# A change to a kernel

A Trainium2 kernel in raw Bass. Each change is traced through the code before it is run; then its result is given, and at the end why.

## The inputs

From the reference program:

~~~python
D_MODEL = 1024
BATCH = 1
SEQ = 256
DEPTH = 1
DEC_BATCH = 8
DEC_SEQ = 8
PAST_LEN = 2048
PAGE_SIZE = 128
MIX_WIDTH = D_MODEL
ATTN_WIDTH = MIX_WIDTH // 2
CONV_CH = MIX_WIDTH - ATTN_WIDTH
N_HEADS = 8
HEAD_DIM = ATTN_WIDTH // N_HEADS
MOBA_BLOCK = 256
MOBA_TOPK = 3
Q_CHUNK = 32
CONV_K = 31
GN_GROUPS = 8
D_FF = ((8 * D_MODEL // 3 + 255) // 256) * 256
DEEPNORM_ALPHA = (2.0 * DEPTH) ** 0.25
DEEPNORM_BETA = (8.0 * DEPTH) ** -0.25
LN_EPS = 1e-5
NEG_INF = -1e30
kernel_name = 'hymba_moba_conformer_macaron_decoder_step'
_drawn_inputs = setup_inputs
def setup_inputs(seed: int = 0) -> dict:
    key = jax.random.key(seed)
    ks = jax.random.split(key, 32)
    n_pages = PAST_LEN // PAGE_SIZE
    n_pool = (DEC_BATCH * n_pages * 5) // 4
    f32 = jnp.float32
    def nrm(k, shape, s):
        return jax.random.normal(k, shape, f32) * s
    w_in = nrm(ks[8], (DEPTH, D_MODEL, 3 * ATTN_WIDTH + 2 * CONV_CH), D_MODEL ** -0.5)
    w_in = w_in.at[:, :, 2 * ATTN_WIDTH:3 * ATTN_WIDTH].multiply(DEEPNORM_BETA)
    page_table = jax.random.permutation(ks[5], n_pool)[:DEC_BATCH * n_pages].reshape(DEC_BATCH, n_pages).astype(jnp.int32)
    return {
        'x_prompt': nrm(ks[0], (BATCH, SEQ, D_MODEL), 1.0),
        'x_sample': nrm(ks[1], (DEC_BATCH, DEC_SEQ, D_MODEL), 1.0),
        'cache_k': nrm(ks[2], (DEPTH, n_pool, N_HEADS, PAGE_SIZE, HEAD_DIM), 1.0),
        'cache_v': nrm(ks[3], (DEPTH, n_pool, N_HEADS, PAGE_SIZE, HEAD_DIM), 1.0),
        'state_conv': nrm(ks[4], (DEPTH, DEC_BATCH, CONV_K - 1, CONV_CH), 1.0),
        'page_table': page_table,
        'c_prompt': nrm(ks[6], (BATCH, D_MODEL), 1.0),
        'c_sample': nrm(ks[7], (DEC_BATCH, D_MODEL), 1.0),
        'w_ada': nrm(ks[9], (DEPTH, D_MODEL, 9 * D_MODEL), D_MODEL ** -0.5),
        'b_ada': nrm(ks[10], (DEPTH, 9 * D_MODEL), 0.02),
        'ffn1_wg': nrm(ks[11], (DEPTH, D_MODEL, D_FF), D_MODEL ** -0.5),
        'ffn1_wu': nrm(ks[12], (DEPTH, D_MODEL, D_FF), D_MODEL ** -0.5),
        'ffn1_wd': nrm(ks[13], (DEPTH, D_FF, D_MODEL), D_FF ** -0.5 * DEEPNORM_BETA),
        'w_in': w_in,
        'w_dw': nrm(ks[14], (DEPTH, CONV_K, CONV_CH), CONV_K ** -0.5),
        'b_dw': nrm(ks[15], (DEPTH, CONV_CH), 0.02),
        'gn_g': 1.0 + nrm(ks[16], (DEPTH, CONV_CH), 0.05),
        'gn_b': nrm(ks[17], (DEPTH, CONV_CH), 0.02),
        'beta_attn': 1.0 + nrm(ks[18], (DEPTH, ATTN_WIDTH), 0.05),
        'beta_conv': 1.0 + nrm(ks[19], (DEPTH, CONV_CH), 0.05),
        'w_out': nrm(ks[20], (DEPTH, MIX_WIDTH, D_MODEL), MIX_WIDTH ** -0.5 * DEEPNORM_BETA),
        'ffn2_wg': nrm(ks[21], (DEPTH, D_MODEL, D_FF), D_MODEL ** -0.5),
        'ffn2_wu': nrm(ks[22], (DEPTH, D_MODEL, D_FF), D_MODEL ** -0.5),
        'ffn2_wd': nrm(ks[23], (DEPTH, D_FF, D_MODEL), D_FF ** -0.5 * DEEPNORM_BETA),
        'ln_g': 1.0 + nrm(ks[24], (DEPTH, 3, D_MODEL), 0.05),
        'ln_b': nrm(ks[25], (DEPTH, 3, D_MODEL), 0.02),
    }
def setup_inputs(seed=0):
    import zlib
    import numpy as np
    out = dict(_drawn_inputs(seed))
    spreads = {}
    factors = {'b_dw': 8.0, 'gn_g': 7.606, 'gn_b': 22.089, 'beta_attn': 64.0, 'beta_conv': 8.0}
    for name, (base, spread) in spreads.items():
        noise = np.random.default_rng([zlib.crc32(name.encode()), seed]).standard_normal(out[name].shape)
        drawn = base * np.exp(spread * noise) if base else spread * noise
        out[name] = __import__('jax').numpy.asarray(drawn.astype(out[name].dtype))
    for name, factor in factors.items():
        out[name] = (out[name] * factor).astype(out[name].dtype)
    return out
~~~

## The kernel

This version passes the check below. Parts that the changes do not touch are left out, as marked.

~~~python
from contextlib import ExitStack
import numpy as np
import concourse.bass as bass
from concourse import mybir
F32 = mybir.dt.float32
F32R = mybir.dt.float32r
I32 = mybir.dt.int32
U32 = mybir.dt.uint32
ALU = mybir.AluOpType
ACT = mybir.ActivationFunctionType
AX = mybir.AxisListType.X
P = 128
D = 1024
NCH = D // P
SEQ = 256
DB, DT = 8, 8
NS = DB * DT
T = SEQ + NS
NH, HD = 8, 64
AW = NH * HD
NHP = AW // P
CC = 512
NCC = CC // P
TAPS = 31
ST = TAPS - 1
PAST, PAGE, BLK = 2048, 128, 256
NPG = PAST // PAGE
NBLK = PAST // BLK
NPOOL = 160
# ... lines 30 to 34 left out
UC = 256
RING = 4
UMAX = NCH * UC
CB = ST + SEQ + DB * (ST + DT)
SB = ST + DT
QPITCH = P + DT
QB = 64 + P + DT + NHP * 2 * QPITCH
C_ID, C_LN, C_GN, C_REL, C_SEL = 0, P, 2 * P, 3 * P, 6 * P
# ... lines 43 to 58 left out
    for at, q0, keys in ((0, 0, P), (P, P, 2 * P)):
# ... lines 60 to 77 left out
ADA, UP1, DN1, WIN, WOUT, UP2, DN2 = (0, 0, 14), (14, 14, 44), (58, 58, 12), (70, 70, 10), (80, 144, 4), (84, 148, 22), (106, 170, 12)
KV0, KVN = 80, 64
ADAN = 9 * D // UC
# ... lines 81 to 84 left out
    before = KV0 // RING
# ... lines 86 to 94 left out
def build(nc, i, o):
    es = ExitStack()
    with es:
        def sb(name, shape, dt=F32, stack=es):
            return stack.enter_context(nc.sbuf_tensor(name, shape, dt))
        def sem(name):
            return es.enter_context(nc.semaphore(name))
        bank = es.enter_context(nc.psum_tensor("bank", [P, 8, 512], F32))
        con = sb("con", [P, C_N])
        xT = sb("xT", [P, NCH, T])
        yT = sb("yT", [P, NCH, T])
        mh = sb("mh", [P, NCH, T], F32R)
        ml = sb("ml", [P, NCH, T], F32R)
        adaT = sb("adaT", [P, 72, 9])
        raw = sb("raw", [P, RING, UMAX])
# ... lines 110 to 116 left out
        pages = sb("pages", [1, DB * NPG], I32)
        tmp = sb("tmp", [P, 4, T])
# ... lines 119 to 122 left out
        with ExitStack() as scope:
            xrow = sb("xrow", [P, 3, D], F32, scope)
            prow = sb("prow", [P, 4, P], F32, scope)
        with ExitStack() as scope:
            yrow = sb("yrow", [P, 3, D], F32, scope)
        with ExitStack() as scope:
# ... lines 129 to 137 left out
            vtok = sb("vtok", [P, 2, AW], F32, scope)
            vsam = sb("vsam", [NS, AW], F32, scope)
# ... lines 140 to 143 left out
            gidf = sb("gidf", [P, 2, 8], F32, scope)
            hit = sb("hit", [P, 2, 8, 3], F32, scope)
            ebase = sb("ebase", [P, 2, 8], F32, scope)
            bmax = sb("bmax", [P, 2, 9], F32, scope)
            nmax = sb("nmax", [P, 2], F32, scope)
# ... lines 149 to 162 stand in the diff
        ktok = pT[:, 1024:2048].rearrange("p (g c) -> p g c", g=2)
        csam = tmp[:, :, :].rearrange("p a t -> p (a t)")[0:NS, 2 * T:2 * T + CC]
        tmp2 = tmp[:, 2:4, :].rearrange("p a t -> p (a t)")
# ... lines 166 to 170 left out
        ident = con[:, C_ID:C_ID + P]
        lnones = con[:, C_LN:C_LN + P]
        gnones = con[:, C_GN:C_GN + P]
        ld_c, c_t = sem("ld_c"), sem("c_t")
        ld_con, ld_par, ld_x, ld_pages, ld_state = sem("ld_con"), sem("ld_par"), sem("ld_x"), sem("ld_pages"), sem("ld_state")
        raw_in = [sem(f"raw_in{k}") for k in range(RING)]
        w_hi, w_lo, w_used = sem("w_hi"), sem("w_lo"), sem("w_used")
        par_t, x_t, c_silu, c_hi, c_lo, par_ready, x_in = (sem(n) for n in ("par_t", "x_t", "c_silu", "c_hi", "c_lo", "par_ready", "x_in"))
        ada_row, ada_t, ada_out = (sem(n) for n in ("ada_row", "ada_t", "ada_out"))
        m_ready, mh_ready, ml_ready, ax_ready, y_ready = (sem(n) for n in ("m_ready", "mh_ready", "ml_ready", "ax_ready", "y_ready"))
# ... lines 181 to 191 left out
        tok_t, tok_out, st_t, st_in, gl_t, gl_out = (sem(n) for n in ("tok_t", "tok_out", "st_t", "st_in", "gl_t", "gl_out"))
        pad_ready, conv_ready = sem("pad_ready"), sem("conv_ready")
        ps_mm, ps_ready, pmax_ready, pexp, pp_ready, pp_t, pp_out, pv_mm, pv_out = (
# ... lines 195 to 199 left out
        kt_ready, kt_hi, kt_lo, k_used, s_evac, own_ready, eb_ready, ex_ready, p_ready, pt_ready, pt_evac, v_used, av_evac = (
# ... lines 201 to 203 left out
        gm_mm, gc_ready, gq_ready, gv_mm, gs_ready, gx_ready, gy_ready = (
            sem(n) for n in ("gm_mm", "gc_ready", "gq_ready", "gv_mm", "gs_ready", "gx_ready", "gy_ready"))
        out_t, out_row, stored = sem("out_t"), sem("out_row"), sem("stored")
# ... lines 207 to 212 stand in the diff
            if ffn == 0:
                with eng.Fori(0, 3) as g:
                    for n in range(3):
                        body(1 + 3 * g + n, 1 + n)
            else:
                with eng.Fori(0, 4) as g:
                    body(1 + 2 * g, 1)
                    body(2 + 2 * g, 2)
                body(9, 9)
# ... lines 222 to 227 stand in the diff
            def slot_of(phase, u):
                return (phase[1] + u) % RING
            def load(phase, u, src, size, wait, turns=0):
                if wait is not None:
                    sp.wait_ge(*wait)
                k = slot_of(phase, u)
                sp.dma_start(raw[:, k, 0:size].rearrange("p (k c) -> p k c", c=UC), src).then_inc(raw_in[k], 16)
# ... lines 235 to 263 left out
            for u, b in enumerate(WIN_ORDER):
                load(WIN, u, cols(i["w_in"], slice(UC * b, UC * b + UC)), NCH * UC, w_free(WIN, u))
            sp.wait_ge(w_used, DN1[0] + DN1[2])
# ... lines 267 to 282 stand in the diff
                        wait = (kt_ready, 16 * j + 2 * (k - RING) + 2)
                    elif j_is_1:
# ... lines 285 to 299 stand in the diff
            load_down(DN2, 1)
            for tt in range(3):
                n = P if tt < 2 else NS
                sp.wait_ge(out_row, 2 * tt + 2)
                dst = o["y_prompt"][0, P * tt:P * tt + P, :] if tt < 2 else o["y_sample"].rearrange("b t f -> (b t) f")
                sp.dma_start(dst, yrow[0:n, tt, :]).then_inc(stored, 16)
            sp.wait_ge(stored, 16 * (1 + 3))
            sp.wait_ge(stored_early, 16 * N_EARLY)
        @block.gpsimd
        def _(pool):
# ... lines 310 to 324 left out
            for c in range(NCC):
                acc = yT[:, NCC + c, :]
                sam = cbuf[:, c, ST + SEQ:CB].rearrange("p (b k) -> p b k", b=DB)
                for k in range(TAPS):
# ... lines 329 to 334 left out
                    if k:
                        pool.wait_ge(pool_step, steps)
                        last = k == TAPS - 1
# ... lines 338 to 342 left out
        def _(act):
# ... lines 344 to 357 left out
            for n, name in enumerate(("b_dw", "gn_g", "gn_b", "beta_attn", "beta_conv")):
                act.dma_start(prow[4 * n:4 * n + 4, 1, :], i[name].rearrange("o (r f) -> (o r) f", f=P)).then_inc(ld_par, 16)
            act.dma_start(prow[0:TAPS * NCC, 2, :], i["w_dw"].rearrange("o k (r f) -> (o k r) f", f=P)).then_inc(ld_par, 16)
# ... lines 361 to 363 left out
            act.copy(chl[:, :, 0:9].rearrange("p k r -> p r k"), cT[:, :].rearrange("p (r k) -> p r k", r=9)).then_inc(c_hi, 1)
            for u in range(3):
                hi(ADA, u)
            def ada_rows(a, a_, used):
                act.wait_ge(w_used, used)
# ... lines 369 to 374 stand in the diff
                    hi(ADA, u + 3)
                else:
                    hi(UP1, u + 3 - ADA[2])
                if u == X_AT:
                    for n in range(6):
                        act.wait_ge(x_t, n + 1)
                        tt, half = n // 2, n % 2
# ... lines 382 to 391 stand in the diff
                def body(pair, pair_):
                    more = per * (pair - pair_)
# ... lines 394 to 429 left out
            def norm(n):
                for q in range(4):
# ... lines 432 to 434 left out
                    act.activation(tmp[:, 2 * (q % 2):2 * (q % 2) + 2, :], yT[:, 2 * q:2 * q + 2, :], ACT.Square).then_inc(sq_ready, 1)
                act.wait_ge(var_ready, n + 1)
                act.activation(tmp[:, 0, :], bank[:, 1, 0:T], ACT.Sqrt, bias=con[:, C_EPS:C_EPS + 1]).then_inc(std_ready, 1)
                for q in range(NCH):
                    act.wait_ge(xn_ready, 4 * n + q // 2 + 1)
                    act.activation(xT[:, q, :], yT[:, q, :], ACT.Identity, scale=par1[:, 72 + 8 * n + q:73 + 8 * n + q],
                                   bias=par1[:, 96 + 8 * n + q:97 + 8 * n + q]).then_inc(x_ready, 1)
                    if n < 2 and q >= 1:
                        act.wait_ge(m_ready, 8 * (1 + 2 * n) + q)
                        act.copy(mh[:, q - 1, :], yT[:, q - 1, :]).then_inc(mh_ready, 1)
# ... lines 445 to 451 stand in the diff
            for u, b in enumerate(WIN_ORDER):
                for cc in range(2):
# ... lines 454 to 456 left out
                    if c >= 16:
                        act.activation(yT[:, c - 16, :], src, ACT.Sigmoid).then_inc(sig_ready, 1)
                    elif c < 4:
                        act.mul(uT[:, c, :], src, HD ** -0.5).then_inc(u_out, 1)
                    elif c < 12:
                        act.copy(uT[:, c, :], src).then_inc(u_out, 1)
# ... lines 463 to 474 left out
            act.copy(gsam.rearrange("p c (b t) -> p c b t", b=DB),
                     cbuf[:, :, ST + SEQ:CB].rearrange("p c (b k) -> p c b k", b=DB)[:, :, :, ST:SB]).then_inc(gs_copy, 1)
            act.wait_ge(gl_t, 1)
            act.copy(cout, bank[0:ST, 6, :]).then_inc(gl_out, 1)
            act.wait_ge(gl_t, 2)
            act.copy(csam, bank[0:NS, 7, :]).then_inc(gl_out, 1)
            act.wait_ge(u_out, 12)
            act.wait_ge(q_zero, 4)
            act.copy(khn, uT[:, 4:8, SEQ:T])
            act.copy(qh, uT[:, 0:NHP, SEQ:T]).then_inc(qs_hi, 1)
            act.wait_ge(qs_hi, 1)
# ... lines 486 to 521 stand in the diff
                elif b2:
                    act.wait_ge(own_ready, 2 * j + 1)
                else:
                    act.wait_ge(own_ready, 2 * j)
                for r in range(2):
                    for e in range(2):
                        at = 64 * r + QPITCH * e
                        ins = act.copy(qbh[64 * r:64 * r + 64, at:at + NHP * 2 * QPITCH].rearrange("p (m c) -> p m c", m=NHP)[:, :, 0:DT],
# ... lines 530 to 535 stand in the diff
                         bank[:, 7, 0:NS].rearrange("p (b m t) -> p m b t", b=2, m=NHP)).then_inc(av_evac, 1)
            def pair_body(j, first=False, last=False):
                for k in range(8):
                    for hf in range(2):
                        act.wait_ge(kt_ready, 16 * j + 2 * k + hf + 1)
# ... lines 541 to 554 stand in the diff
                act.wait_ge(pt_ready, 5 * j + 5)
                act.copy(po[:, :], bank[0:NS, 6, 0:2 * P]).then_inc(pt_evac, 1)
                if not first:
                    attn_out(j - 1)
            act.wait_ge(stored_early, 16 * N_EARLY)
            pair_body(0, first=True)
            with act.Fori(1, 3) as j:
                pair_body(j)
            pair_body(3, last=True)
# ... lines 564 to 569 stand in the diff
            for c in range(NCC):
                act.wait_ge(gx_ready, c + 1)
                act.activation(tmp[:, c, :], yT[:, NCC + c, :], ACT.Silu, scale=par2[:, 4 + c:5 + c], bias=par2[:, 8 + c:9 + c]).then_inc(gy_ready, 1)
            for n, c in enumerate(MIX_ORDER):
                act.wait_ge(m_ready, 16 + n + 1)
# ... lines 575 to 583 stand in the diff
                else:
                    hi(UP2, u - 2)
# ... lines 586 to 589 left out
            for n in range(6):
# ... lines 591 to 593 left out
                act.copy(yrow[0:w, tt, 512 * half:512 * half + 512], bank[0:w, 2 + n, :]).then_inc(out_row, 1)
        @block.vector
        def _(dve):
            step = [0]
            def link(ins):
                ins.then_inc(dve_step, 1)
                step[0] = step[0] + 1
                dve.wait_ge(dve_step, step[0])
            def lo(phase, u, size=NCH * UC, more=0):
                k = (phase[1] + u) % RING
                dve.wait_ge(w_hi, phase[0] + u + 1 + more)
                dve.tensor_tensor(wlo[:, slot_w(phase, u), 0:size], raw[:, k, 0:size], whi[:, slot_w(phase, u), 0:size].bitcast(F32),
                                  ALU.subtract).then_inc(w_lo, 1)
            def lo_down(phase, u):
                lo(phase, u, DN_CHUNKS[u % 3] * UC)
# ... lines 609 to 614 stand in the diff
            dve.tensor_copy(dwT[:, :], bank[:, 1, 256:380]).then_inc(par_ready, 1)
# ... lines 616 to 623 stand in the diff
                                  par1[:, bass.ds(2 * a, 2)].unsqueeze(2).to_broadcast([P, 2, 9]), ALU.add).then_inc(ada_out, 1)
# ... lines 625 to 646 stand in the diff
                link(dve.tensor_tensor(samples(y), samples(x), per_seq(sc), ALU.mult))
                dve.tensor_tensor(samples(y), samples(y), per_seq(sh), ALU.add).then_inc(m_ready, 1)
            def low(n, count):
                dve.wait_ge(mh_ready, count)
                dve.tensor_tensor(ml[:, n, :], yT[:, n, :], mh[:, n, :].bitcast(F32), ALU.subtract).then_inc(ml_ready, 1)
            def add_residual(sub, n, src, ready):
# ... lines 653 to 656 left out
                dve.tensor_tensor(samples(yT[:, n, :]), samples(yT[:, n, :]), samples(xT[:, n, :]), ALU.add).then_inc(y_ready, 1)
# ... lines 658 to 705 left out
            def norm(n):
                dve.wait_ge(mean_ready, n + 1)
                dve.wait_ge(y_ready, 8 * (n + 1))
                for q in range(4):
                    y = yT[:, 2 * q:2 * q + 2, :]
                    dve.tensor_tensor(y, y, bank[:, 0:1, 0:T].to_broadcast([P, 2, T]), ALU.subtract).then_inc(yc_ready, 1)
# ... lines 712 to 714 left out
                def scale(q):
                    y = yT[:, 2 * q:2 * q + 2, :]
                    dve.tensor_tensor(y, y, tmp[:, 1:2, :].to_broadcast([P, 2, T]), ALU.mult).then_inc(xn_ready, 1)
                scale(0)
                for q in range(NCH):
                    if q % 2 == 0 and q < 6:
# ... lines 721 to 737 stand in the diff
            half_gate(2)
            down(0, DN1, WIN, 0)
            norm(0)
            for u, b in enumerate(WIN_ORDER):
                if u + 3 < WIN[2]:
                    lo(WIN, u + 3)
                if u in (2, 3):
                    for cc in range(2):
# ... lines 746 to 749 left out
                        dve.tensor_tensor(cbuf[:, c, ST:ST + SEQ], src[:, 0:SEQ], yT[:, c, 0:SEQ], ALU.mult)
                        dve.tensor_tensor(cbuf[:, c, ST + SEQ:CB].rearrange("p (b k) -> p b k", b=DB)[:, :, ST:SB],
# ... lines 752 to 774 stand in the diff
            dve.wait_ge(qs_lo, 1)
            dve.wait_ge(ko_hi, 1)
# ... lines 777 to 779 left out
            def q_low(j, b2, first=False):
# ... lines 781 to 783 left out
                for r in range(2):
                    for e in range(2):
                        at = 64 * r + QPITCH * e
# ... lines 787 to 789 left out
            def score_chunk(j, g):
# ... lines 791 to 793 left out
                sc = s[:, b2, P * n:P * n + 512].rearrange("p (n k) -> p n k", n=4)
# ... lines 795 to 799 left out
            def attn_rows(j):
                for b2 in range(2):
                    dve.wait_ge(acc_ready, 2 * j + b2 + 1)
                    for g in range(4):
                        rr = slice(32 * g, 32 * g + 32)
                        acc = bank[rr, 2 * b2 + g % 2, :].rearrange("p (h r d) -> p h r d", h=4, r=2)[:, :, g // 2, :]
                        ins = dve.tensor_tensor(ahead[rr, b2], acc, con[rr, C_HEAD:C_HEAD + 4].unsqueeze(2).to_broadcast([32, 4, HD]), ALU.mult)
                    link(ins)
                    dve.tensor_reduce(arow[:, b2, :], ahead[:, b2].rearrange("p h d -> p d h"), AX, ALU.add).then_inc(arow_ready, 1)
            def pair_body(j, first=False, last=False):
# ... lines 810 to 847 left out
                for b2 in range(2):
                    sc = s[:, b2, 0:PAST // 2].rearrange("p (n k) -> p n k", n=NBLK)
# ... lines 850 to 870 left out
            for c in range(NCC):
                dve.wait_ge(gm_mm, c + 1)
                y = yT[:, NCC + c, :]
                dve.tensor_tensor(y, y, bank[:, 4 + c, 0:T], ALU.subtract).then_inc(gc_ready, 1)
            for c in range(NCC):
# ... lines 876 to 878 left out
                dve.tensor_tensor(y, y, tmp[:, c, :], ALU.mult).then_inc(gx_ready, 1)
            for c in range(NCC):
                dve.wait_ge(gy_ready, c + 1)
                dve.tensor_scalar(yT[:, NCC + c, :], tmp[:, c, :], par2[:, 16 + c:17 + c], None, ALU.mult).then_inc(m_ready, 1)
# ... lines 883 to 891 stand in the diff
                dve.tensor_scalar(yT[:, c, :], yT[:, c, :], par2[:, 12 + c:13 + c], None, ALU.mult).then_inc(m_ready, 1)
                if c:
                    low(c - 1, 16 + NCC + c)
            low(NHP - 1, 24)
# ... lines 896 to 908 left out
        @block.tensor
        def _(pe):
# ... lines 911 to 920 stand in the diff
                for n in range(6):
                    tt, half = n // 2, n % 2
                    w = P if tt < 2 else NS
                    if n >= 4:
                        pe.wait_ge(x_in, n - 3)
# ... lines 926 to 928 left out
            def ada_turn(a, a_):
                pe.wait_ge(ada_row, a + 1)
                if a_ >= 2:
                    pe.wait_ge(ada_out, a - 1)
                for cc in range(2):
                    ins = pe.matmul(bank[:, 6 + a_ % 2, 9 * cc:9 * cc + 9], rows[:, a_ % 2, P * cc:P * cc + P], con[0:18, C_SEL:C_SEL + 9],
                                    start=True, stop=True)
                ins.then_inc(ada_t, 1)
            def ada_product(a, a_, slot, ready):
# ... lines 938 to 940 left out
                for kk in range(NCH):
                    for x, w in enumerate((whi, wlo)):
                        ins = pe.matmul(bank[0:18, 4 + a_ % 2, 0:UC], chl[:, kk, :], w[:, slot, UC * kk:UC * kk + UC],
                                        start=(kk == 0 and x == 0), stop=(kk == NCH - 1 and x == 1))
                ins.then_inc(w_used, 1)
# ... lines 946 to 951 stand in the diff
                    turn_x()
            def product(b, slot, cc, parts, start=True, stop=True, ready=None):
                for n, (kk, h_, l_) in enumerate(parts):
                    if ready is not None:
# ... lines 956 to 963 left out
            def up(ffn, phase, ml0):
                gr, sr, ur, hr = g_ready[ffn], silu_ready[ffn], u_ready[ffn], h_ready[ffn]
                per = stride(ffn)
                def body(pair, pair_):
                    for x in range(2):
# ... lines 969 to 978 left out
                        if ffn == 0:
                            ada_product(ADA[2] + 2 * pair + x, ADA[2] + 2 * pair_ + x, slot_w(phase, u_ + 1), phase[0] + u + 2)
                up_pairs(pe, ffn, body)
                if ffn == 0:
# ... lines 983 to 992 stand in the diff
                            pe.wait_ge(y_ready, n0 + 2 * (nb - 2) + cc + 1)
                        ready = (lambda n: pe.wait_ge(hlr, 8 * third + n + 1)) if nb == 0 and cc == 0 else None
# ... lines 995 to 1048 left out
            def prompt_qk(h):
                r = slice(64 * (h % 2), 64 * (h % 2) + 64)
                if h >= 2:
                    pe.wait_ge(ps_ready, h - 1)
                q, k = uT[r, h // 2, :], uT[r, 4 + h // 2, :]
                pe.matmul(bank[:, h % 2, 0:P], q[:, 0:P], k[:, 0:P], start=True, stop=True)
                pe.matmul(bank[:, h % 2, P:3 * P], q[:, P:2 * P], k[:, 0:2 * P], start=True, stop=True).then_inc(ps_mm, 1)
            def prompt_turn(h):
                pe.wait_ge(pp_ready, h + 1)
# ... lines 1058 to 1064 stand in the diff
                if h >= 4:
                    pe.wait_ge(pv_out, h // 2 - 1)
                r = slice(64 * (h % 2), 64 * (h % 2) + 64)
                b = 4 + h // 2 % 2
                v = [vtok[:, n, HD * h:HD * h + HD] for n in range(2)]
                p_ = ppT[:, h % 2, :]
                pe.matmul(bank[r, b, 0:P], v[0], p_[:, 0:P], start=True, stop=True)
                pe.matmul(bank[r, b, P:2 * P], v[0], p_[:, P:2 * P], start=True, stop=False)
                pe.matmul(bank[r, b, P:2 * P], v[1], p_[:, 2 * P:3 * P], start=False, stop=True).then_inc(pv_mm, 1)
# ... lines 1074 to 1084 stand in the diff
                if hf == 0 and k % 4 == 0:
                    pe.wait_ge(q_lo, 2 * j + b2 + 1)
                if hf == 0 and k % 2 == 0 and not (first and g < 2):
# ... lines 1088 to 1101 left out
            def page_view(k, pp, h):
                at = 1024 * pp + P * h
# ... lines 1104 to 1106 left out
            def pair_keys(j, kv4, turns, first=False):
                for k in range(8):
                    raw_wait(k, kv4, turns)
                    for hf in range(2):
                        if not (first and k == 0):
                            pe.wait_ge(kt_lo, 16 * j + 2 * k + hf - 1)
                        for h in range(4 * hf, 4 * hf + 4):
                            for pp in range(2):
                                at = BLK * (h % 2) + P * pp
# ... lines 1116 to 1145 left out
            def pair_values(j, kv4, turns, between=None):
                pe.wait_ge(pt_evac, 5 * j + 5)
                for k in range(8):
                    c, b2 = k % 4, k // 4
                    raw_wait(k, kv4, turns)
                    for pp in range(2):
                        n = NBLK * b2 + 2 * c + pp
                        for hf in range(2):
                            at = 1024 * pp + 512 * hf
                            ins = pe.matmul(bank[:, 2 * b2 + hf, :], pT[:, P * n:P * n + P], raw[:, k % RING, at:at + 512],
                                            start=(c == 0 and pp == 0), stop=False)
                    ins.then_inc(v_used, 1)
                    if between is not None and k in between:
                        between[k]()
                    if c == 3:
                        for hf in range(2):
                            ins = pe.matmul(bank[:, 2 * b2 + hf, :].rearrange("p (h r d) -> p h r d", h=4, r=2)[:, :, 0, :],
                                            po[:, P * b2:P * b2 + P], vsam[:, 256 * hf:256 * hf + 256].rearrange("k (h d) -> k h d", h=4),
                                            start=False, stop=True)
                        ins.then_inc(acc_ready, 1)
            def attn_turn(j, first=False):
                if not first:
                    pe.wait_ge(av_evac, j)
                for b2 in range(2):
                    pe.wait_ge(arow_ready, 2 * j + b2 + 1)
                    for e in range(2):
                        cols = con[:, C_SUM:C_SUM + NS].rearrange("p (m e t) -> p m e t", m=NHP, e=2)[:, :, e, :]
                        at = 32 * b2
# ... lines 1174 to 1192 left out
            pe.wait_ge(pt_evac, 20)
            pe.wait_ge(conv_ready, NCC)
# ... lines 1195 to 1204 stand in the diff
                for cc in range(2):
                    if u >= 2:
# ... lines 1207 to 1231 left out
    arrays, ins, outs = {}, {}, {}
# ... lines 1233 to 1235 left out
        ins[name] = nc.dram_tensor(f"in_{name}", a.shape, mybir.dt.from_np(a.dtype), kind="ExternalInput").ap()
# ... lines 1237 to 1241 left out
~~~

## The check

Each version is built for the chip and then run in the instruction-level simulator with its race detector on. The run must end, and the outputs must be finite and agree with the reference within bounds. A version can fail by a data race, a semaphore race, a deadlock, NaN or inf, wrong values, a read of memory that it has not written, or a refusal by the build. The simulator fills memory that was never written with NaN and refuses most reads of bytes that still belong to an earlier tile.

## Change 1, to the kernel above

~~~diff
--- before.py
+++ after.py
@@ -149,14 +149,14 @@
             ebias = sb("ebias", [P, 2], F32, scope)
             rt = sb("rt", [P, 2], F32, scope)
             ri = sb("ri", [P, 2], F32, scope)
-            pm = sb("pm", [P, 2, 2], F32, scope)
-            pz = sb("pz", [P, 2, 2], F32, scope)
-            pr = sb("pr", [P, 2, 2], F32, scope)
+            ps_ = sb("ps_", [P, 3, 3 * P], F32, scope)
+            pm = sb("pm", [P, 3, 2], F32, scope)
+            pz = sb("pz", [P, 3, 2], F32, scope)
+            pr = sb("pr", [P, 3, 2], F32, scope)
         khn, kln, qh, ql = (t_[:, n, 0:NHP * NS].rearrange("p (m t) -> p m t", m=NHP)
                             for t_, n in ((mh, 0), (ml, 0), (mh, 1), (ml, 1)))
         sflat = s[:, :, :].rearrange("p b c -> p (b c)")
         strow = pT[0:4 * ST, 0:2 * CC].rearrange("p (g c) -> p g c", g=2)
-        ps_ = sflat[:, 0:768].rearrange("p (a c) -> p a c", a=2)
         ksam = sflat[0:NS, 768:768 + AW]
         cout = sflat[0:ST, 1280:1280 + CC]
         ppT = pT[:, 0:768].rearrange("p (a c) -> p a c", a=2)
@@ -207,6 +207,9 @@
         stored_early = sem("stored_early")
         N_EARLY = 1 + 3 * DB + 4
         X_AT = 4
+        MOD_AT = 10
+        def mod_chunks(u):
+            return range(2 * (u - MOD_AT), 2 * (u - MOD_AT) + 2) if MOD_AT <= u < MOD_AT + 4 else ()
         block = es.enter_context(nc.Block())
         def up_pairs(eng, ffn, body):
             body(0, 0)
@@ -222,6 +225,17 @@
             body(10, 10)
         def stride(ffn):
             return 4 if ffn == 0 else 2
+        def load_pages(eng, cache, seq, c, k, which, wait):
+            engine = mybir.EngineType.SP if eng is nc.sync else mybir.EngineType.Activation
+            page = [nc.values_load(pages[0:1, bass.ds(NPG * seq + 4 * c + x, 1)], engines=[engine], min_val=0, max_val=NPOOL - 1,
+                                   skip_runtime_bounds_check_because="a page table holds indices into the pool, as the reference reads it")
+                    for x in which]
+            if wait is not None:
+                eng.wait_ge(*wait)
+            for x, at in zip(which, page):
+                eng.dma_start(raw[64 * (x % 2):64 * (x % 2) + 64, k % RING, 1024 * (x // 2):1024 * (x // 2) + 1024]
+                              .rearrange("p (h f) -> p h f", h=NH),
+                              i["cache_" + cache][0][bass.ds(at, 1)].rearrange("a h (p r) d -> p (a h) (r d)", r=2)).then_inc(raw_in[k % RING], 16)
         @block.sync
         def _(sp):
             sp.dma_start(con[:, :], i["consts"]).then_inc(ld_con, 16)
@@ -267,16 +281,25 @@
             for g in range(2):
                 sp.dma_start(strow[:, g, :], i["state_conv"][0, 4 * g:4 * g + 4].rearrange("b k c -> (b k) c")).then_inc(ld_state, 16)
             sp.wait_ge(ld_pages, 16)
-            def load_pages(cache, seq, c, k, wait):
-                sp.wait_ge(*wait)
-                for x in range(4):
-                    page = sp.value_load(pages[0:1, bass.ds(NPG * seq + 4 * c + x, 1)], min_val=0, max_val=NPOOL - 1)
-                    sp.dma_start(raw[64 * (x % 2):64 * (x % 2) + 64, k % RING, 1024 * (x // 2):1024 * (x // 2) + 1024]
-                                 .rearrange("p (h f) -> p h f", h=NH),
-                                 cache[0][bass.ds(page, 1)].rearrange("a h (p r) d -> p (a h) (r d)", r=2)).then_inc(raw_in[k % RING], 16)
+            def store_rows():
+                sp.wait_ge(tok_out, 6)
+                sp.wait_ge(gl_out, 2)
+                for t_, name in ((vtok, "v_prompt_new"), (ktok, "k_prompt_new")):
+                    for pg in range(2):
+                        sp.dma_start(o[name][0, 0, pg].rearrange("h p d -> p h d"), t_[:, pg, :].rearrange("p (h d) -> p h d", h=NH)).then_inc(stored_early, 16)
+                for b in range(DB):
+                    r = slice(DT * b, DT * b + DT)
+                    sp.dma_start(o["v_sample_new"][0, b].rearrange("h t d -> t h d"), vsam[r, :].rearrange("t (h d) -> t h d", h=NH)).then_inc(stored_early, 16)
+                    sp.dma_start(o["k_sample_new"][0, b].rearrange("h t d -> t h d"), ksam[r, :].rearrange("t (h d) -> t h d", h=NH)).then_inc(stored_early, 16)
+                    sp.dma_start(o["conv_sample_new"][0, b, ST - DT:ST, :], csam[r, :]).then_inc(stored_early, 16)
+                sp.dma_start(o["conv_prompt_new"][0, 0], cout).then_inc(stored_early, 16)
             for k in range(8):
-                load_pages(i["cache_k"], k // 4, k % 4, k,
+                load_pages(sp, "k", k // 4, k % 4, k, range(4) if k < RING else (0, 1),
                            (w_lo, WIN[0] + WIN[2] - RING + k + 1) if k < RING else (kt_ready, 2 * (k - RING) + 2))
+                if k == RING - 1:
+                    store_rows()
+            def sp_pages(cache, seq, c, k, wait):
+                load_pages(sp, cache, seq, c, k, (0, 1), wait)
             def kv_round(j, j_is_1):
                 for k in range(8):
                     if k >= RING:
@@ -285,15 +308,15 @@
                         wait = (kt_ready, 2 * (k + RING) + 2)
                     else:
                         wait = (v_used, 8 * (j - 2) + k + RING + 1)
-                    load_pages(i["cache_k"], 2 * j + k // 4, k % 4, k, wait)
+                    sp_pages("k", 2 * j + k // 4, k % 4, k, wait)
                 for k in range(8):
                     wait = (kt_ready, 16 * j + 2 * (k + RING) + 2) if k < RING else (v_used, 8 * (j - 1) + k - RING + 1)
-                    load_pages(i["cache_v"], 2 * (j - 1) + k // 4, k % 4, k, wait)
+                    sp_pages("v", 2 * (j - 1) + k // 4, k % 4, k, wait)
             kv_round(1, True)
             with sp.Fori(2, 4) as j:
                 kv_round(j, False)
             for k in range(8):
-                load_pages(i["cache_v"], 6 + k // 4, k % 4, k, (v_used, 8 * 2 + k + RING + 1) if k < RING else (v_used, 24 + k - RING + 1))
+                sp_pages("v", 6 + k // 4, k % 4, k, (v_used, 8 * 2 + k + RING + 1) if k < RING else (v_used, 24 + k - RING + 1))
             for u in range(WOUT[2]):
                 load(WOUT, u, cols(i["w_out"], slice(UC * u, UC * u + UC)), NCH * UC, (v_used, 24 + RING + u + 1))
             load_up(UP2, 1)
@@ -369,6 +392,10 @@
                 if a_ >= 2:
                     act.wait_ge(ada_t, a - 1)
                 act.copy(rows[:, a_ % 2, :], bank[0:18, 4 + a_ % 2, 0:UC]).then_inc(ada_row, 1)
+            def split_m(u):
+                for n in mod_chunks(u):
+                    act.wait_ge(m_ready, n + 1)
+                    act.copy(mh[:, n, :], yT[:, n, :]).then_inc(mh_ready, 1)
             for u in range(ADA[2]):
                 ada_rows(u, u, u + 1)
                 if u + 3 < ADA[2]:
@@ -382,10 +409,8 @@
                         w = P if tt < 2 else NS
                         act.copy(xT[:, 4 * half:4 * half + 4, P * tt:P * tt + w],
                                  bank[:, n % 4, :].rearrange("p (c t) -> p c t", t=P)[:, :, 0:w]).then_inc(x_in, 1)
-            def split_m(n0):
-                for n in range(NCH):
-                    act.wait_ge(m_ready, n0 + n + 1)
-                    act.copy(mh[:, n, :], yT[:, n, :]).then_inc(mh_ready, 1)
+                split_m(u - 1)
+            split_m(ADA[2] - 1)
             def up(ffn, phase, down):
                 gr, sr, hr, hhr = g_ready[ffn], silu_ready[ffn], h_ready[ffn], hh_ready[ffn]
                 per = stride(ffn)
@@ -445,7 +470,6 @@
                 if n < 2:
                     act.wait_ge(m_ready, 8 * (2 + 2 * n))
                     act.copy(mh[:, 7, :], yT[:, 7, :]).then_inc(mh_ready, 1)
-            split_m(0)
             up(0, UP1, DN1)
             down(DN1, WIN)
             norm(0)
@@ -486,36 +510,29 @@
             for e in range(2):
                 ins = act.copy(koh[0:64, :, :].rearrange("p (m e) t -> p m e t", e=2)[:, :, e, :], khn[64 * e:64 * e + 64, :, :].bitcast(F32))
             ins.then_inc(ko_hi, 1)
-            act.wait_ge(tok_out, 6)
-            act.wait_ge(gl_out, 2)
-            for t_, name in ((vtok, "v_prompt_new"), (ktok, "k_prompt_new")):
-                for pg in range(2):
-                    act.dma_start(o[name][0, 0, pg].rearrange("h p d -> p h d"), t_[:, pg, :].rearrange("p (h d) -> p h d", h=NH)).then_inc(stored_early, 16)
-            for b in range(DB):
-                r = slice(DT * b, DT * b + DT)
-                act.dma_start(o["v_sample_new"][0, b].rearrange("h t d -> t h d"), vsam[r, :].rearrange("t (h d) -> t h d", h=NH)).then_inc(stored_early, 16)
-                act.dma_start(o["k_sample_new"][0, b].rearrange("h t d -> t h d"), ksam[r, :].rearrange("t (h d) -> t h d", h=NH)).then_inc(stored_early, 16)
-                act.dma_start(o["conv_sample_new"][0, b, ST - DT:ST, :], csam[r, :]).then_inc(stored_early, 16)
-            act.dma_start(o["conv_prompt_new"][0, 0], cout).then_inc(stored_early, 16)
             def prompt_exp(h):
                 act.wait_ge(pmax_ready, h + 1)
                 for q, (a, b) in enumerate(((0, P), (P, 3 * P))):
-                    ins = act.activation(ps_[:, h % 2, a:b], ps_[:, h % 2, a:b], ACT.Exp, bias=pm[:, h % 2, q:q + 1],
-                                         accum_out=pz[:, h % 2, q:q + 1])
+                    ins = act.activation(ps_[:, h % 3, a:b], ps_[:, h % 3, a:b], ACT.Exp, bias=pm[:, h % 3, q:q + 1],
+                                         accum_out=pz[:, h % 3, q:q + 1])
                 ins.then_inc(pexp, 1)
             def prompt_turned(h):
                 act.wait_ge(pp_t, h + 1)
                 if h >= 2:
                     act.wait_ge(pv_mm, h - 1)
                 act.copy(ppT[:, h % 2, :], bank[:, 2 + h % 2, 0:384]).then_inc(pp_out, 1)
-                if h % 2:
-                    act.wait_ge(pv_mm, h + 1)
-                    act.copy(yT[:, h // 2, 0:SEQ], bank[:, 4 + h // 2 % 2, 0:SEQ]).then_inc(pv_out, 1)
+            def prompt_out(m):
+                act.wait_ge(pv_mm, 2 * m + 2)
+                act.copy(yT[:, m, 0:SEQ], bank[:, 4 + m % 2, 0:SEQ]).then_inc(pv_out, 1)
+            prompt_exp(0)
+            prompt_exp(1)
             for h in range(NH):
-                prompt_exp(h)
-                if h:
-                    prompt_turned(h - 1)
-            prompt_turned(NH - 1)
+                if h + 2 < NH:
+                    prompt_exp(h + 2)
+                prompt_turned(h)
+                if h and h % 2 == 0:
+                    prompt_out(h // 2 - 1)
+            prompt_out(NHP - 1)
             def q_high(j, b2, first=False):
                 if first:
                     act.wait_ge(qs_hi, 1)
@@ -530,6 +547,8 @@
                                        qh[64 * e:64 * e + 64, :, bass.ds(DT * (2 * j + b2), DT)].bitcast(F32))
                 ins.then_inc(q_hi, 1)
             q_high(0, 0, True)
+            def act_pages(cache, seq, c, k, wait=None):
+                load_pages(act, cache, seq, c, k, (2, 3), wait)
             def attn_out(j):
                 act.wait_ge(at_mm, j + 1)
                 act.copy(yT[:, 0:NHP, bass.ds(SEQ + 2 * DT * j, 2 * DT)].rearrange("p m (b t) -> p m b t", b=2),
@@ -541,14 +560,34 @@
                         if hf == 0 and not (first and k < 2):
                             act.wait_ge(k_used, 8 * j + k - 1)
                         act.copy(kh[:, k % 2, 2 * hf:2 * hf + 2, :], bank[:, 2 * hf:2 * hf + 2, :]).then_inc(kt_hi, 1)
+                    if k < RING:
+                        act_pages("k", 2 * j + (k + RING) // 4, k, k)
+                    elif first:
+                        act_pages("k", 2, k - RING, k)
+                    else:
+                        act_pages("v", 2 * (j - 1), k - RING, k)
                     if k == 4:
                         q_high(j, 1)
+                def behind_values(k):
+                    wait = (v_used, 8 * (j - 1) + k + 1)
+                    if k < RING:
+                        act_pages("v", 2 * (j - 1) + 1, k, k, wait)
+                    elif last:
+                        act_pages("v", 2 * j, k - RING, k, wait)
+                    else:
+                        act_pages("k", 2 * (j + 1), k - RING, k, wait)
+                if not first:
+                    for k in range(3):
+                        behind_values(k)
                 act.wait_ge(eb_ready, j + 1)
                 for b2 in range(2):
                     ins = act.activation(s[:, b2, :], s[:, b2, :], ACT.Exp, bias=ebias[:, b2:b2 + 1], accum_out=rt[:, b2:b2 + 1])
                 ins.then_inc(ex_ready, 1)
                 if not last:
                     q_high(j + 1, 0)
+                if not first:
+                    for k in range(3, 8):
+                        behind_values(k)
                 for r in range(4):
                     act.wait_ge(pt_ready, 5 * j + r + 1)
                     act.copy(pT[:, 512 * r:512 * r + 512], bank[:, 4 + r % 2, :]).then_inc(pt_evac, 1)
@@ -564,6 +603,8 @@
             for c in range(NCC):
                 act.wait_ge(gc_ready, c + 1)
                 act.activation(tmp[:, c, :], yT[:, NCC + c, :], ACT.Square).then_inc(gq_ready, 1)
+            for k in range(RING):
+                act_pages("v", 7, k, k, (v_used, 24 + k + 1))
             for c in range(NCC):
                 act.wait_ge(gv_mm, c + 1)
                 act.activation(tmp[:, c, :], bank[:, 4 + c, 0:T], ACT.Sqrt, bias=con[:, C_EPS:C_EPS + 1]).then_inc(gs_ready, 1)
@@ -575,9 +616,9 @@
                 act.copy(mh[:, c, :], yT[:, c, :]).then_inc(mh_ready, 1)
                 if n == NCC - 1:
                     act.wait_ge(k_used, 32)
+                    attn_out(3)
                     hi(WOUT, 0)
                     hi(WOUT, 1)
-                    attn_out(3)
             for u in range(WOUT[2]):
                 if u < 2:
                     hi(WOUT, u + 2)
@@ -609,6 +650,8 @@
             dve.wait_ge(c_hi, 1)
             dve.tensor_tensor(chl[:, :, 9:18].rearrange("p k r -> p r k"), cT[:, :].rearrange("p (r k) -> p r k", r=9),
                               chl[:, :, 0:9].rearrange("p k r -> p r k").bitcast(F32), ALU.subtract).then_inc(c_lo, 1)
+            for u in range(3):
+                lo(ADA, u)
             dve.wait_ge(par_t, 1)
             dve.tensor_copy(par1[:, :], bank[:, 1, 0:120]).then_inc(par_ready, 1)
             dve.tensor_copy(par2[:, :], bank[:, 1, 128:148])
@@ -616,8 +659,6 @@
             dve.wait_ge(par_ready, 2)
             one = par1[:, 0:72].rearrange("p (a b n) -> p a b n", a=3, b=3)[:, :, 1, :]
             link(dve.tensor_scalar(one, one, 1.0, None, ALU.add))
-            for u in range(3):
-                lo(ADA, u)
             def ada_turn(a, a_):
                 dve.wait_ge(ada_t, a + 1)
                 dve.tensor_tensor(adaT[:, bass.ds(2 * a, 2), :], bank[:, 6 + a_ % 2, 0:18].rearrange("p (c r) -> p c r", c=2),
@@ -625,22 +666,13 @@
             def half_gate(sub):
                 g = adaT[:, (3 * sub + 2) * NCH:(3 * sub + 3) * NCH, :]
                 link(dve.tensor_scalar(g, g, 0.5, None, ALU.mult))
-            for u in range(ADA[2]):
-                if u + 3 < ADA[2]:
-                    lo(ADA, u + 3)
-                else:
-                    lo(UP1, u + 3 - ADA[2])
-                if u >= 1:
-                    ada_turn(u - 1, u - 1)
-            dve.wait_ge(ada_out, 12)
-            half_gate(0)
             def samples(ap):
                 return ap[:, SEQ:T].rearrange("p (b t) -> p b t", b=DB)
             def vec(sub, kind, n):
                 return adaT[:, (3 * sub + kind) * NCH + n, :]
             def per_seq(v):
                 return v[:, 1:9].unsqueeze(2).to_broadcast([P, DB, DT])
-            def modulate(sub, n, count):
+            def modulate(sub, n):
                 x, y = xT[:, n, :], yT[:, n, :]
                 sc, sh = vec(sub, 1, n), vec(sub, 0, n)
                 dve.tensor_scalar(y[:, 0:SEQ], x[:, 0:SEQ], sc[:, 0:1], sh[:, 0:1], ALU.mult, ALU.add)
@@ -721,17 +753,29 @@
                         scale(q // 2 + 1)
                     if n < 2:
                         dve.wait_ge(x_ready, 8 * n + q + 1)
-                        modulate(n + 1, q, None)
+                        modulate(n + 1, q)
                         if q:
                             low(q - 1, 8 * (n + 1 + (n == 1)) + q)
                 if n < 2:
                     low(7, 8 * (n + 1 + (n == 1)) + 8)
-            dve.wait_ge(x_in, 6)
-            for n in range(NCH):
-                modulate(0, n, None)
-                if n:
-                    low(n - 1, n)
-            low(7, 8)
+            for u in range(ADA[2]):
+                if u + 3 < ADA[2]:
+                    lo(ADA, u + 3)
+                else:
+                    lo(UP1, u + 3 - ADA[2])
+                if u >= 1:
+                    ada_turn(u - 1, u - 1)
+                if u == MOD_AT:
+                    dve.wait_ge(ada_out, 8)
+                    dve.wait_ge(x_in, 6)
+                for n in mod_chunks(u):
+                    modulate(0, n)
+                for n in mod_chunks(u - 1):
+                    low(n, n + 1)
+            for n in mod_chunks(ADA[2] - 1):
+                low(n, n + 1)
+            dve.wait_ge(ada_out, 12)
+            half_gate(0)
             up(0, UP1, DN1)
             ada_turn(ADAN - 1, ADAN - 1)
             dve.wait_ge(ada_out, ADAN)
@@ -752,23 +796,24 @@
                                           samples(src), samples(yT[:, c, :]), ALU.mult).then_inc(glu_ready, 1)
             def prompt_scores(h):
                 dve.wait_ge(ps_mm, h + 1)
-                if h >= 2:
-                    dve.wait_ge(pp_t, h - 1)
-                sc = ps_[:, h % 2, :]
+                if h >= 3:
+                    dve.wait_ge(pp_t, h - 2)
+                sc = ps_[:, h % 3, :]
                 dve.scalar_tensor_tensor(sc, con[:, C_REL:C_REL + 384], 2.0 ** -(h + 1), bank[:, h % 2, 0:384], ALU.mult, ALU.add).then_inc(ps_ready, 1)
                 dve.wait_ge(ps_ready, h + 1)
-                dve.tensor_reduce(pm[:, h % 2, 0:1], sc[:, 0:P], AX, ALU.max, negate=True)
-                dve.tensor_reduce(pm[:, h % 2, 1:2], sc[:, P:3 * P], AX, ALU.max, negate=True).then_inc(pmax_ready, 1)
+                dve.tensor_reduce(pm[:, h % 3, 0:1], sc[:, 0:P], AX, ALU.max, negate=True)
+                dve.tensor_reduce(pm[:, h % 3, 1:2], sc[:, P:3 * P], AX, ALU.max, negate=True).then_inc(pmax_ready, 1)
             def prompt_probs(h):
                 dve.wait_ge(pexp, h + 1)
-                link(dve.reciprocal(pr[:, h % 2, :], pz[:, h % 2, :]))
-                dve.tensor_scalar(ps_[:, h % 2, 0:P], ps_[:, h % 2, 0:P], pr[:, h % 2, 0:1], None, ALU.mult)
-                dve.tensor_scalar(ps_[:, h % 2, P:3 * P], ps_[:, h % 2, P:3 * P], pr[:, h % 2, 1:2], None, ALU.mult).then_inc(pp_ready, 1)
+                link(dve.reciprocal(pr[:, h % 3, :], pz[:, h % 3, :]))
+                dve.tensor_scalar(ps_[:, h % 3, 0:P], ps_[:, h % 3, 0:P], pr[:, h % 3, 0:1], None, ALU.mult)
+                dve.tensor_scalar(ps_[:, h % 3, P:3 * P], ps_[:, h % 3, P:3 * P], pr[:, h % 3, 1:2], None, ALU.mult).then_inc(pp_ready, 1)
+            prompt_scores(0)
+            prompt_scores(1)
             for h in range(NH):
-                prompt_scores(h)
-                if h:
-                    prompt_probs(h - 1)
-            prompt_probs(NH - 1)
+                if h + 2 < NH:
+                    prompt_scores(h + 2)
+                prompt_probs(h)
             dve.wait_ge(qs_hi, 1)
             dve.tensor_tensor(kln, uT[:, 4:8, SEQ:T], khn.bitcast(F32), ALU.subtract)
             dve.tensor_tensor(ql, uT[:, 0:NHP, SEQ:T], qh.bitcast(F32), ALU.subtract).then_inc(qs_lo, 1)
@@ -883,9 +928,9 @@
                 if c:
                     low(NCC + c - 1, 16 + c)
             low(7, 16 + NCC)
+            attn_rows(3)
             lo(WOUT, 0)
             lo(WOUT, 1)
-            attn_rows(3)
             dve.wait_ge(av_evac, 4)
             dve.wait_ge(pv_out, 4)
             for c in range(NHP):
@@ -911,10 +956,11 @@
             pe.wait_ge(ld_con, 16)
             pe.wait_ge(ld_c, 32)
             pe.transpose(bank[:, 0, 384:456], prow[0:72, 3, :], ident[0:72, 0:72]).then_inc(c_t, 1)
-            pe.wait_ge(ld_par, 16 * 9)
-            pe.transpose(bank[:, 1, 0:120], prow[0:120, 0, :], ident[0:120, 0:120])
-            pe.transpose(bank[:, 1, 128:148], prow[0:20, 1, :], ident[0:20, 0:20])
-            pe.transpose(bank[:, 1, 256:380], prow[0:TAPS * NCC, 2, :], ident[0:124, 0:124]).then_inc(par_t, 1)
+            def turn_params():
+                pe.wait_ge(ld_par, 16 * 9)
+                pe.transpose(bank[:, 1, 0:120], prow[0:120, 0, :], ident[0:120, 0:120])
+                pe.transpose(bank[:, 1, 128:148], prow[0:20, 1, :], ident[0:20, 0:20])
+                pe.transpose(bank[:, 1, 256:380], prow[0:TAPS * NCC, 2, :], ident[0:124, 0:124]).then_inc(par_t, 1)
             def turn_x():
                 pe.wait_ge(ld_x, 32)
                 pe.wait_ge(par_ready, 2)
@@ -946,6 +992,8 @@
             pe.wait_ge(c_lo, 1)
             for u in range(ADA[2]):
                 ada_product(u, u, slot_w(ADA, u), u + 1)
+                if u == 1:
+                    turn_params()
                 if u >= 1:
                     ada_turn(u - 1, u - 1)
                 if u == X_AT:
@@ -983,10 +1031,10 @@
                     ada_turn(ADAN - 1, ADAN - 1)
             def down(ffn, phase, n0):
                 hlr = hl_ready[ffn]
-                if ffn == 0:
-                    pe.wait_ge(ada_out, ADAN)
                 for u in range(phase[2]):
                     nb, third = u // 3, u % 3
+                    if ffn == 0 and u == 3:
+                        pe.wait_ge(ada_out, ADAN)
                     pe.wait_ge(w_lo, phase[0] + u + 1)
                     for cc in range(2):
                         if nb >= 2 and third == 0:
@@ -1058,7 +1106,7 @@
                 if h >= 2:
                     pe.wait_ge(pp_out, h - 1)
                 for n in range(3):
-                    ins = pe.transpose(bank[:, 2 + h % 2, P * n:P * n + P], ps_[:, h % 2, P * n:P * n + P], ident)
+                    ins = pe.transpose(bank[:, 2 + h % 2, P * n:P * n + P], ps_[:, h % 3, P * n:P * n + P], ident)
                 ins.then_inc(pp_t, 1)
             def prompt_pv(h):
                 pe.wait_ge(pp_out, h + 1)
@@ -1074,11 +1122,14 @@
             pe.wait_ge(tok_out, 6)
             pe.wait_ge(st_in, 2)
             prompt_qk(0)
+            prompt_qk(1)
             for h in range(NH):
-                if h + 1 < NH:
-                    prompt_qk(h + 1)
+                if h + 2 < NH:
+                    prompt_qk(h + 2)
                 prompt_turn(h)
-                prompt_pv(h)
+                if h:
+                    prompt_pv(h - 1)
+            prompt_pv(NH - 1)
             def scores(j, k, hf, first):
                 g, b2 = k // 2, k // 4
                 pe.wait_ge(kt_lo, 16 * j + 2 * k + hf + 1)
@@ -1195,10 +1246,11 @@
             pe.wait_ge(av_evac, 3)
             for c in range(NCC):
                 pe.matmul(bank[:, 4 + c, 0:T], gnones, yT[:, NCC + c, :], start=True, stop=True).then_inc(gm_mm, 1)
-            for c in range(NCC):
-                pe.wait_ge(gq_ready, c + 1)
-                pe.matmul(bank[:, 4 + c, 0:T], gnones, tmp[:, c, :], start=True, stop=True).then_inc(gv_mm, 1)
-            pair_values(3, 14, 0)
+            def group_variances():
+                for c in range(NCC):
+                    pe.wait_ge(gq_ready, c + 1)
+                    pe.matmul(bank[:, 4 + c, 0:T], gnones, tmp[:, c, :], start=True, stop=True).then_inc(gv_mm, 1)
+            pair_values(3, 14, 0, {RING - 1: group_variances})
             attn_turn(3)
             for u in range(WOUT[2]):
                 pe.wait_ge(w_lo, WOUT[0] + u + 1)
~~~

### Trace

1. The diff, in order.
 - SBUF: `ps_` becomes its own `[P, 3, 384]` tensor instead of a view of `sflat`; `pm`, `pz`, `pr` go from 2 slots to 3.
 - `MOD_AT = 10` and `mod_chunks` are new.
 - `load_pages` becomes shared by SP and ACT, with page indices from `nc.values_load`; `store_rows` moves from ACT to SP.
 - ACT: `split_m` moves into the ADA loop. Prompt softmax runs two heads ahead with `prompt_out` apart. `act_pages` and `behind_values` load half of each K/V chunk. `attn_out(3)` goes before `hi(WOUT, ...)`.
 - DVE: `lo(ADA, 0..2)` goes earlier, `modulate(0, n)` moves into the ADA loop, prompt loops are re-pipelined, `attn_rows(3)` goes before `lo(WOUT, ...)`.
 - PE: `turn_params` runs after product 1, the `ada_out` wait in `down` moves to `u == 3`, the prompt pipeline is re-staged, `group_variances` runs inside `pair_values(3)`.

2. Space. `ps_` adds 3*384*4 = 4608 bytes per partition and the small three add 24 together. Several declarations are omitted, so no total can be formed. The old `ps_` view covered `sflat[:, 0:768]`; `ksam` starts at 768, so its removal frees bytes and overlaps nothing.

3. `turn_params`. Can DVE and PE block each other? PE needs `w_lo` 1 and 2 for products 0 and 1. DVE now issues `lo(ADA, 0..2)` before `dve.wait_ge(par_t, 1)`. Those need `w_hi` from ACT, whose three `hi(ADA, u)` precede the row loop. PE then turns the parameters into bank 1 while ADA uses banks 4 to 7. `turn_x` at u = 4 still waits `par_ready` 2 before reusing banks 0 to 3. The first DVE read of `par1` follows its own copy and `par_ready` wait.

4. Modulation inside ADA. `modulate(0, n)` reads adaT columns n and 8+n. Turn a fills 2a and 2a+1, so eight turns fill 0..15, which is `dve.wait_ge(ada_out, 8)`; by u = 10, turns 0..9 have been issued. `x_in` 6 comes from ACT at u = 4.
 - Trip u = 10: DVE makes chunks 0 and 1. ACT's `split_m(10)` is at the end of ACT u = 11, after `hi(UP1, 0)`.
 - Trip u = 11: DVE `lo(UP1, 0)` finds that `hi`; `ada_turn(10)` needs PE u = 11, which needs `w_lo` 12 (DVE u = 8) and `ada_row` 11 (ACT u = 10). Then `low(0, 1)` and `low(1, 2)` wait on `mh_ready` 1 and 2, from `split_m(10)`.
 - Trip u = 13: modulate 6 and 7, low 4 and 5; after the loop `split_m(13)` gives `mh_ready` 8 and low 6 and 7 finish.
 Each chunk appears once and no wait points forward. `half_gate(0)` touches columns 16..23 and waits `ada_out` 12, which covers them.

5. Later `ada_out` wait in `down`. What did it protect during u = 0..2? The last `ada_turn` already waits `ada_row` at ADAN, so ACT has read banks 4 and 5; only DVE's reads of banks 6 and 7 remain. The line choosing the bank for nb = 0 is left out. The reuse wait at `nb >= 2` fits a rotation of four banks, and the delay to nb = 1 fits 4/5 then 6/7, but this is not proved by print.

6. Prompt pipeline. PE `prompt_qk(h+2)` waits `ps_ready` h+1, so the score bank has been read. `prompt_scores(h)` for h >= 3 waits `pp_t` h-2, meaning head h-3 is out of `ps_[h % 3]`. `pm` of head h-3 was read by its exp, and DVE waited `pexp` for it; `pz` of head h-3 was read by DVE before `pmax_ready` of head h lets ACT rewrite it.
 - Head 0: qk 0, 1, 2, then turn 0; ACT exp 0, 1, 2 then turned 0.
 - Iteration 2: DVE scores 4 needs `pp_t` 2 (turn 1, PE iteration 1). PE turn 2 needs `pp_ready` 3, after that. PE pv 1 needs `pp_out` 2, given in ACT iteration 1. ACT `prompt_out(0)` waits `pv_mm` 2.
 - PE pv 4 in iteration 5 wants `pv_out` 1, available from ACT h = 2; pv 6 wants 2, from ACT h = 4.
 - The last: pv 7 gives `pv_mm` 8 and `prompt_out(3)` takes it.
 `ppT[h % 2]` is rewritten only after `pv_mm` h-1, so pv h-2 is done.

7. `store_rows` on SP. The removed ACT waits `tok_out` 6 and `gl_out` 2 reappear on SP before the stores. ACT's prompt work is still behind `tok_out` through PE. Count: 4 + 24 + 1 = 29 = `N_EARLY`. ACT waits `stored_early` before pair 0, so the first key split, hence scores in `s` and writes over `ktok` in pT, come after the stores land. SP's waits need nothing from the later keys.

8. K/V chunks against each other. Each chunk still adds 4*16 = 64 to `raw_in`, now two DMAs from each queue. The Trainium skill warns on its DMA page that only the full count shows landed data and that two in-flight uses of one semaphore can fill each other's count. Could a later use fill an earlier count? A slot's next load on SP waits `kt_ready` or `v_used` of its previous use, which follows PE's full wait; ACT must do the same.
 - Pair 0, k = 0: ACT has waited `kt_ready` 2, loads sequence 1 chunk 0, slot 0; SP waits the same 2. k = 4: ACT at 10, sequence 2; SP `2*(0+4)+2` = 10.
 - Pair 1, k = 4: ACT at 16+10 loads v sequence 0; SP `16+10`.
 - Pair 2, behind k = 0: `v_used` 9, v sequence 3; SP 8+4-4+1 = 9. Behind k = 4: 13, key sequence 6; SP round 3 gives 8+0+4+1 = 13.
 - Pair 3, behind k = 4: v sequence 6 at 21; SP 16+0+4+1 = 21. Final: v 7 at 25..28 on both.
 All chunks pair off exactly, so uses of a slot never overlap.

9. First read of `pages` on ACT: no direct `ld_pages` wait is printed, but the first `act_pages` follows `kt_ready` 2, which follows PE's wait on SP loads issued after `sp.wait_ge(ld_pages, 16)`. The order is transitive.

10. Could `behind_values` stall? Values 0..3 have slots loaded in the key loop; 4..6 need behind 0..2, issued before exp, and 7 needs behind 3, after it. Waiting through `v_used` 8j before `pt_evac` agrees with PE having to finish pT before it is rewritten. The `between` calls for middle pairs are left out, so a cycle there is not visible.

11. Tail. `v_used` 28 is posted before `between[3]`, so ACT's four final loads are issued before it needs `gv_mm`; squares were posted earlier. Variances use banks 4..7, values 0..3. DVE `attn_rows(3)` needs `acc_ready`, not WOUT; ACT `attn_out(3)` then needs `at_mm` 4, which follows it. No cycle results.

12. `eng is nc.sync` and the `values_load` keyword rest on builder behaviour not shown; no rule contradicts them.

13. No fault follows from the printed lines. The riskiest access is ACT's DMA into a `raw` slot, closed by its `kt_ready` or `v_used` wait equal to SP's. The remaining doubt is the unseen bank choice in `down`, the middle `between` calls, and space. A pass is forecast.

Verdict before the run: it passes the check (chance of passing: 77 in 100).

### Result

The version passed the check.

## Why change 1 passed

A near version deadlocked:

~~~text
DeadlockException: Deadlock detected!
simulate(): machine quiescent with 34 timeline(s) still parked — deadlock:
  core 0 I-11437: parked on SemWait { wait: SyncWait { sync_type: semaphore, id: 198, ant_name: Some("v_used"), wait_mode: sem_ge_imm, wait_value: Some(25), wait_reg: None }, receive_overhead_ns: 0 }
  core 0 I-11584: parked on SemWait { wait: SyncWait { sync_type: semaphore, id: 198, ant_name: Some("v_used"), wait_mode: sem_ge_imm, wait_value: Some(25), wait_reg: None }, receive_overhead_ns: 4 }
[cut]
~~~

From that version to this one:

~~~diff
--- before.py
+++ after.py
@@ -601,9 +601,9 @@
                 pair_body(j)
             pair_body(3, last=True)
-            for k in range(RING):
-                act_pages("v", 7, k, k, (v_used, 24 + k + 1))
             for c in range(NCC):
                 act.wait_ge(gc_ready, c + 1)
                 act.activation(tmp[:, c, :], yT[:, NCC + c, :], ACT.Square).then_inc(gq_ready, 1)
+            for k in range(RING):
+                act_pages("v", 7, k, k, (v_used, 24 + k + 1))
             for c in range(NCC):
                 act.wait_ge(gv_mm, c + 1)
@@ -1247,8 +1247,9 @@
             for c in range(NCC):
                 pe.matmul(bank[:, 4 + c, 0:T], gnones, yT[:, NCC + c, :], start=True, stop=True).then_inc(gm_mm, 1)
-            for c in range(NCC):
-                pe.wait_ge(gq_ready, c + 1)
-                pe.matmul(bank[:, 4 + c, 0:T], gnones, tmp[:, c, :], start=True, stop=True).then_inc(gv_mm, 1)
-            pair_values(3, 14, 0)
+            def group_variances():
+                for c in range(NCC):
+                    pe.wait_ge(gq_ready, c + 1)
+                    pe.matmul(bank[:, 4 + c, 0:T], gnones, tmp[:, c, :], start=True, stop=True).then_inc(gv_mm, 1)
+            pair_values(3, 14, 0, {RING - 1: group_variances})
             attn_turn(3)
             for u in range(WOUT[2]):
~~~

The tail is where this version could most easily have hung. ACT now issues half of the last value loads, `act_pages("v", 7, k, k, (v_used, 24 + k + 1))`, and its queue is in order. Those waits need `v_used` 25 to 28, which PE posts only inside `pair_values(3, ...)`.

In the near version the loads stood before ACT's squares, and PE did the variance matmuls before `pair_values(3, 14, 0)`. ACT therefore stood at `v_used` 25, PE at `gq_ready` 1, which only ACT's square raises: a cycle. The message names two instructions parked on `v_used` with `wait_value: Some(25)`; likely these are ACT's first load and SP's matching one. PE's wait is not among the printed lines of the message.

Two moves break the cycle; by the printed waits either one alone would break it. The squares, `.then_inc(gq_ready, 1)`, now precede the loads. `{RING - 1: group_variances}` runs the variances after k = 3, once `v_used` stands at 28, so ACT's four load waits are met before it must wait for `gv_mm`. Values 4 to 7, which need those loads, come after. The variances use banks 4 to 7 and the value sums banks 0 to 3.

The rule comes from the code's waits and the message: a queue may not wait for a count whose producer waits for a later instruction of that queue.

The trace in hindsight. The forecast was right. Step 11 decided it: `v_used` 28 comes before `between[3]`, and the squares are posted before the loads. One detail of steps 1 and 8 is false: not every chunk is split between the queues, since `range(4) if k < RING else (0, 1)` has SP load all four parts of the first four key chunks; their count is still 64, so the conclusion stands.

Step 8's recount agrees: 2*(0+4)+2 = 10, 8+4-4+1 = 9, 8+0+4+1 = 13, 16+0+4+1 = 21. In step 7, 4 + 24 + 1 = 29 matches `N_EARLY`.

Steps 5 and 10 rest partly on left-out lines, the bank choice in `down` and the middle `between` calls; step 2 formed no space total, and step 12 left the builder's handling open. The pass settles these for the build and the simulator; a run on the chip is not run.

To carry over. When half of a load stream moves onto a compute queue, check for each of its waits whether the producer first needs a later instruction of that same queue, especially at the tail.
